# A change to a kernel

A Trainium2 kernel in raw Bass. Each change is traced through the code before it is run; then its result is given, and at the end why.

## The inputs

From the reference program:

~~~python
D_MODEL = 1024
BATCH = 1
SEQ = 256
DEPTH = 2
N_EVEN = (DEPTH + 1) // 2
N_ODD = DEPTH // 2
GLA_HEADS = 4
GLA_DK = 64
GLA_DV = 128
GLA_GATE_RANK = 16
GLA_GATE_TAU = 16.0
GLA_CHUNK = 64
DSA_HEADS = 4
DSA_HEAD_DIM = 128
IDX_HEADS = 8
IDX_DIM = 64
DSA_TOPK = 256
POOL_WINDOWS = (2, 4, 8, 16)
POOL_GROUPS = 4
POOL_CH = 128
SB_HEADS = 4
SB_HEAD_DIM = 128
BLOCK_Q = 128
ROPE_THETA = 10000.0
NORM_EPS = 1e-6
D_FF = ((8 * D_MODEL + 3 * 256 - 1) // (3 * 256)) * 256
AB_SPLITS = (GLA_HEADS * GLA_DK, GLA_HEADS * GLA_DK, GLA_HEADS * GLA_DV, GLA_GATE_RANK,
             GLA_HEADS * GLA_DV,
             DSA_HEADS * DSA_HEAD_DIM, DSA_HEADS * DSA_HEAD_DIM, DSA_HEADS * DSA_HEAD_DIM,
             IDX_HEADS * IDX_DIM, IDX_DIM, IDX_HEADS)
AB_IN = sum(AB_SPLITS)
D_MIX_AB = GLA_HEADS * GLA_DV + DSA_HEADS * DSA_HEAD_DIM
CD_SPLITS = (POOL_GROUPS * POOL_CH, SB_HEADS * SB_HEAD_DIM, SB_HEADS * SB_HEAD_DIM,
             SB_HEADS * SB_HEAD_DIM)
def setup_inputs(seed=0):
    out = dict(first_inputs(seed))
    for name, value in second_inputs(seed + 1).items():
        if name != "x":
            out[name + "_2"] = value
    return out
def setup_inputs(seed=0):
    import zlib
    import numpy as np
    out = dict(_drawn_inputs(seed))
    spreads = {}
    factors = {'gla_gate_b': 8.0,
     'dsa_q_norm': 5.413,
     'dsa_k_norm': 6.76,
     'sb_q_norm': 5.036,
     'sb_k_norm': 4.875,
     'lambda_q1_2': 6.035,
     'lambda_k1_2': 5.227,
     'lambda_q2_2': 2.91,
     'attn_subln_g_2': 4.968,
     'ffn_norm_g_2': 4.506,
     'final_norm_g_2': 2.716}
    for name, (base, spread) in spreads.items():
        noise = np.random.default_rng([zlib.crc32(name.encode()), seed]).standard_normal(out[name].shape)
        drawn = base * np.exp(spread * noise) if base else spread * noise
        out[name] = __import__('jax').numpy.asarray(drawn.astype(out[name].dtype))
    for name, factor in factors.items():
        out[name] = (out[name] * factor).astype(out[name].dtype)
    return out
~~~

## The kernel

This version passes the check below. Parts that the changes do not touch are left out, as marked.

~~~python
import math
import concourse.bass as bass
from concourse import mybir
from concourse.alu_op_type import AluOpType as ALU
F32 = mybir.dt.float32
F32R = mybir.dt.float32r
I32 = mybir.dt.int32
ACT = mybir.ActivationFunctionType
AX = mybir.AxisListType.X
T = 256
M = 16
L = T + M
D = 1024
KC = D // 128
# ... lines 15 to 21 left out
E_N = 16
CAP = 2 * L // E_N
# ... lines 24 to 74 left out
LOADS += ["q2", "k2", "v2", "cx", "cc", "cb", ("o2", 0), ("o2", 1)]
LOADS += [(x, 0, i) for i in range(3) for x in "gu"] + [("d", 0, 0)]
REFILLS = [([("d", 0, 0), ("g", 1, 0)], ("g", 0, 0)), ([("u", 1, 0), ("g", 1, 1)], ("g", 0, 1)),
           ([("u", 1, 1), ("g", 1, 2)], ("g", 0, 2)), ([("u", 1, 2)], ("d", 0, 0)), ([("g", 1, 3)], ("d", 0, 1)),
# ... lines 79 to 85 stand in the diff
    LOADS += [(x, _e, i) for i in range(4) for x in "gu" if (x, _e, i) not in BESIDE]
    LOADS += [("d", _e, i) for i in range(4) if ("d", _e, i) not in BESIDE]
PAIR_FROM = 4
PAIRED = {("u", e, i): ("g", e, i) for e in range(PAIR_FROM, E_N) for i in range(4) if (e, i) != (E_N - 1, 3)}
PAIRED.update({("d", e, i + 1): ("d", e, i) for e in range(PAIR_FROM, E_N) for i in (0, 2) if e < E_N - 1})
# ... lines 91 to 113 left out
CD_PLACES = 4
# ... lines 115 to 127 left out
def sa_done(layer, part):
    return 2 * layer + part + 2
class Use:
    def __init__(self, t, full, n, taken, before, done):
        self.t, self.full, self.n, self.taken, self.before, self.done = t, full, n, taken, before, done
    def v(self, *shape):
        a = self.t[:, 0:math.prod(shape)]
        if len(shape) == 1:
            return a
        if len(shape) == 2:
            return a.rearrange("p (a b) -> p a b", b=shape[1])
        return a.rearrange("p (a b c) -> p a b c", b=shape[1], c=shape[2])
# ... lines 140 to 151 left out
        before = self.n_taken[i]
# ... lines 153 to 162 left out
        return self.uses[key]
class Slot:
    def __init__(self, t, sem, n, prev, r=None):
        self.t, self.sem, self.n, self.prev, self.left, self.r = t, sem, n, prev, None, r
    def v(self, a, b):
# ... lines 168 to 173 stand in the diff
    def __init__(self, nc):
        with nc.sbuf_tensor("RING_R", [128, RING, SLOT], F32R) as r:
            self.r = r
        self.t = nc.alloc_sbuf_tensor("RING_T", [128, RING, SLOT], F32)
        self.sems = [nc.alloc_semaphore(f"weights{i}") for i in range(RING)]
        self.slots, n, there = {}, [0] * RING, [None] * RING
        for j, key in enumerate(LOADS):
            i = (j + 1) % RING
            head = self.slots.get(PAIRED.get(key))
# ... lines 183 to 186 left out
            n[i] += 16 * PIECES_OF.get(key, 1)
# ... lines 188 to 211 left out
SEMS = [
# ... lines 213 to 215 left out
    "topk", "state", "nsq", "norm", "logit", "soft", "softmax", "silu_g", "mix",
    "mixhi", "mixlo", "outhi", "outlo", "rawhi", "rawlo", "rawrow", "hh", "hl", "hi", "lo", "unit", "silu", "hidhi", "hid",
# ... lines 218 to 221 left out
class Kit:
    def __init__(self, nc, A, out):
        sbt = nc.alloc_sbuf_tensor
        self.A, self.out = A, out
        self.sem = {n: nc.alloc_semaphore(n) for n in SEMS}
# ... lines 227 to 246 left out
        self.ring = Ring(nc)
# ... lines 248 to 292 left out
        for x, i in BESIDE.items():
            there[i] = self.first[x] = Slot(places[i], self.sem[f"ex{i}"], there[i].n + 16 * PIECES_OF.get(x, 1), there[i])
# ... lines 295 to 308 left out
    def out_high(self, name, i):
        if name == "diff":
            return (self.split_hi[0], *self.split_hi[4:6])[i % 3].rearrange("p (a b) -> p a b", b=128)
        return self.last_unit[name == "cd"][:, OUT_PLACE[i]]
# ... lines 313 to 324 left out
        self.MIX = s.take(KC, T)
# ... lines 326 to 343 left out
        self.S = s.take(3, 2, 128)
# ... lines 345 to 372 left out
class CdViews:
    def __init__(self, s):
        self.MIX = s.take(KC, T)
# ... lines 376 to 388 left out
class DiffViews:
    def __init__(self, t, r, a, p, s, h):
        self.LM, self.RT = t.take(4), t.take(3)
        self.MIX = t.take(KC, L)
        self.OT, self.CX = self.MIX[:, 0:4, :], self.MIX[:, 4:8, :]
        self.SW = self.MIX
# ... lines 395 to 404 left out
class ExpertViews:
    def __init__(self, s):
# ... lines 407 to 411 left out
        self.OH = s.take(3, E_N * CAP)
# ... lines 413 to 418 left out
        self.OG, self.OGT, self.Y = s.take(3, E_N * 64), s.take(8, L), s.take(2, D)
# ... lines 420 to 442 left out
def pe_chunk(nc, k, key, wap, j, h, n, hn=None, busy=0):
    u = pe_bank(nc, k, key)
    pe_busy(nc, k, u, busy)
    for c in range(KC):
        if hn is not None:
            nc.tensor.wait_ge(k.sem["hn"], hn + c + 1)
        ins = nc.tensor.matmul(u.t[:, 0:n], wap[:, c, j * 128:(j + 1) * 128], h[:, c, :], start=c == 0, stop=c == KC - 1)
    ins.then_inc(u.full, 1)
    return u
# ... lines 452 to 454 left out
        ins = nc.tensor.matmul(u.t[0:m, :], h[:, c, r:r + m], wap[:, c, :], start=c == 0, stop=c == KC - 1)
# ... lines 456 to 479 left out
    nc.tensor.wait_ge(k.sem["squares"], 6 * OUT_STATS.index(name) + 6)
    nc.tensor.matmul(u.t[:, 0:L - c0], k.cc("ones"), k.H[:, 0, c0:L], start=True, stop=False)
    nc.tensor.wait_ge(k.sem["square"], SQ[name] + KC)
    nc.tensor.matmul(u.t[:, 0:L - c0], k.cc("ones"), k.H[:, KC - 1, c0:L], start=False, stop=True).then_inc(u.full, 1)
# ... lines 484 to 490 stand in the diff
    for m in range(KC):
        pe.matmul(u.t[:, 0:n], wh[:, m, :], mh[:, m, :], start=m == 0, stop=False)
        pe.matmul(u.t[:, 0:n], wh[:, m, :], ml[:, m, :], start=False, stop=False)
        ins = pe.matmul(u.t[:, 0:n], wl[:, m, :], mh[:, m, :], start=False, stop=m == KC - 1)
    ins.then_inc(u.full, 1)
    return u
def pe_out_proj(nc, k, name, mix, n, inputs=()):
    for c in range(KC):
# ... lines 499 to 501 left out
        if c in OUT_PARTS[name]:
            u = pe_out_parts(nc, k, name, c, n)
        elif c == 0 and inputs:
# ... lines 505 to 514 stand in the diff
    pe, s, v, P, ring = nc.tensor, k.sem, k.ab, k.banks, k.ring
    ones = k.cc("ones")
    pe.wait_ge(s["ones_in"], 16)
    PeStat(nc, k, "mix0", M).upto(KC)
    def ada(i, busy=4):
        w = ring["ada", 0, i]
# ... lines 521 to 564 left out
    def chunk(name, j):
        w = ring[name]
        if j == 0:
            pe.wait_ge(w.sem, w.n)
        u = pe_chunk(nc, k, (name, j), w.v(KC, 512), j, k.HX, T)
# ... lines 570 to 577 left out
        ins = pe.transpose(u.v(2, 8)[:, i, :], v.IWR[0:8, i * 128:(i + 1) * 128], k.cc("ident")[0:8, 0:8])
# ... lines 579 to 592 left out
    w = ring["gv"]
# ... lines 594 to 599 left out
    for i in range(2):
        bb = [pe_bank(nc, k, ("gla", i, par)) for par in range(2)]
        for hd in range(4):
            p, r = hd // 2, 64 * (hd % 2)
            ins = pe.matmul(bb[hd % 2].t[:, p * 128:(p + 1) * 128], KEf[r:r + 64, p, i * 128:(i + 1) * 128],
                            QEf[r:r + 64, p, i * 128:(i + 1) * 128], start=True, stop=True)
            if hd >= 2:
                ins.then_inc(bb[hd % 2].full, 1)
# ... lines 608 to 613 left out
    def score(i, grp):
        nk = 128 * (i + 1)
        bb = [pe_bank(nc, k, ("score", i, grp, par)) for par in range(2)]
        for j in range(2):
            for par in range(2):
                r = 64 * par
                ins = pe.matmul(bb[par].t[:, j * nk:(j + 1) * nk], v.IQ[r:r + 64, grp * 2 + j, i * 128:(i + 1) * 128],
                                v.IKR[r:r + 64, 0, 0:nk], start=True, stop=True)
                if j:
                    ins.then_inc(bb[par].full, 1)
# ... lines 624 to 641 left out
    bb = [pe_bank(nc, k, ("gla_o", par)) for par in range(2)]
    w = ring["dk"]
# ... lines 644 to 650 left out
    for par in range(2):
        for p in range(2):
            hd, r = 2 * p + par, 64 * par
            for i in range(2):
                o = bb[par].t[:, p * 256 + i * 128:p * 256 + i * 128 + 128]
# ... lines 656 to 660 left out
            if p == 1:
                ins.then_inc(bb[par].full, 1)
# ... lines 663 to 671 left out
    w = ring["dv"]
# ... lines 673 to 712 left out
    def last_gate(half):
        w = ring["gr"]
# ... lines 715 to 727 left out
        pe.wait_ge(P["av", i].taken, P["av", i].done)
    w = ring["abo", 0]
    pe.wait_ge(w.sem, w.n)
# ... lines 731 to 741 stand in the diff
    pe.wait_ge(w.sem, w.n)
    for c in range(4, KC):
        u = pe_out_parts(nc, k, "ab", c, T)
# ... lines 745 to 747 left out
def pe_ffn(nc, k, layer):
# ... lines 749 to 763 left out
    def gate_up_first():
        uses = [pe_bank(nc, k, ("raw", layer, n), takers=2) for n in range(4)]
        units = [unit() for _ in range(4)]
        for c in range(KC):
            pe.wait_ge(s["rawhi"], 9 * layer + c + 2)
            for u, (n, uh, ul) in zip(uses, units):
# ... lines 770 to 773 left out
        for u, (n, uh, ul) in zip(uses, units):
# ... lines 775 to 780 left out
    def gate_up(i):
        for j in range(2):
            u = pe_bank(nc, k, ("gu", layer, 2 * i + j))
            for z in range(2):
                n, uh, ul = unit()
                o = u.t[:, z * T:(z + 1) * T]
                for c in range(KC):
                    if (i, j, z) == (1, 0, 0):
                        pe.wait_ge(s["hl"], 8 * layer + c + 1)
                    wh, wl = uh[:, c * 128:(c + 1) * 128], ul[:, c * 128:(c + 1) * 128]
                    pe.matmul(o, wh, v.HH[:, 0, c, :], start=c == 0, stop=False)
                    pe.matmul(o, wh, v.HH[:, 1, c, :], start=False, stop=False)
                    ins = pe.matmul(o, wl, v.HH[:, 0, c, :], start=False, stop=c == KC - 1)
# ... lines 794 to 797 left out
    bb = []
    def down(i):
        for j in range(2):
# ... lines 801 to 803 left out
            for m in range(8):
                o = bb[m // 2].t[:, (m % 2) * T:(m % 2 + 1) * T]
                wh, wl = uh[:, m * 128:(m + 1) * 128], ul[:, m * 128:(m + 1) * 128]
                pe.matmul(o, wh, v.HR[:, f % NHD, 0, :], start=f == 0 and m % 2 == 0, stop=False, skip_group_check=True)
                pe.matmul(o, wh, v.HR[:, f % NHD, 1, :], start=False, stop=False, skip_group_check=True)
                ins = pe.matmul(o, wl, v.HR[:, f % NHD, 0, :], start=False, stop=f == 21, skip_group_check=True)
                if f == 21 and m % 2:
                    ins.then_inc(bb[m // 2].full, 1)
# ... lines 812 to 815 left out
    for i in range(1, 11):
        gate_up(i)
        if i == 1:
            bb += [pe_bank(nc, k, ("ffn", layer, j), takers=2, hold=True) for j in range(4)]
        down(i - 1)
    down(10)
def pe_cd(nc, k):
    pe, s, v, P, ring = nc.tensor, k.sem, k.cd, k.banks, k.ring
    def chunk(name, j, hn=None):
        w = ring[name]
        if j == 0:
            pe.wait_ge(w.sem, w.n)
        u = pe_chunk(nc, k, (name, j), w.v(KC, 512), j, k.HX, T, hn)
        if j == 3:
            w.left = (u.full, u.n)
    def first():
# ... lines 832 to 835 left out
        w = ring["sq"]
# ... lines 837 to 846 left out
    def by_halves(name, j):
        w, n = ring[name], CD_AT[name, j]
        u = pe_bank(nc, k, (name, j))
        wh, wl = v.UH[:, n % CD_PLACES], w.out(w.r, j)
        pe.wait_ge(s["xlo"], KC)
        pe.wait_ge(s["cdlo"], n + 1)
        for m in range(KC):
            pe.matmul(u.t[:, 0:T], wh[:, m, :], v.XH[:, m, :], start=m == 0, stop=False)
            pe.matmul(u.t[:, 0:T], wh[:, m, :], v.XL[:, m, :], start=False, stop=False)
            ins = pe.matmul(u.t[:, 0:T], wl[:, m, :], v.XH[:, m, :], start=False, stop=m == KC - 1)
# ... lines 857 to 859 left out
    def rows_by_halves(i):
        w = ring["sv"]
        wh, wl = ring["sk"].r.rearrange("p (k n) -> p k n", n=512), w.r.rearrange("p (k n) -> p k n", n=512)
        u = pe_bank(nc, k, ("sv", i))
        for c in range(KC):
            pe.wait_ge(s["cdlo"], CD_AT["sv", c // 2] + 1)
            xh, xl = v.XH[:, c, 128 * i:128 * i + 128], v.XL[:, c, 128 * i:128 * i + 128]
            pe.matmul(u.t[:, :], xh, wh[:, c, :], start=c == 0, stop=False)
            pe.matmul(u.t[:, :], xh, wl[:, c, :], start=False, stop=False)
            ins = pe.matmul(u.t[:, :], xl, wh[:, c, :], start=False, stop=c == KC - 1)
# ... lines 870 to 889 left out
    after = k.cc("after")
# ... lines 891 to 912 left out
def pe_diff(nc, k):
    pe, s, v, P, ring = nc.tensor, k.sem, k.diff, k.banks, k.ring
# ... lines 915 to 928 left out
    def first():
# ... lines 930 to 933 left out
        units = [parts("q2", j) for j in range(4)]
# ... lines 935 to 949 left out
    def chunk(name, j):
        u = pe_bank(nc, k, (name, j))
        uh, ul = parts(name, j)
        for c in range(KC):
            wh, wl = uh[:, c * 128:(c + 1) * 128], ul[:, c * 128:(c + 1) * 128]
# ... lines 955 to 964 left out
    def rows(i):
        r, m = TILES[i]
        u = pe_bank(nc, k, ("v2", i))
        for z in range(4):
            uh, ul = parts("v2", z)
            for c in (2 * z, 2 * z + 1):
                o, x, y = u.t[0:m, :], v.HH[:, c, r:r + m], v.HL[:, c, r:r + m]
                wh, wl = uh[:, (c % 2) * 512:(c % 2 + 1) * 512], ul[:, (c % 2) * 512:(c % 2 + 1) * 512]
# ... lines 973 to 1046 left out
def pe_experts(nc, k):
    pe, s, v, P, ring = nc.tensor, k.sem, k.ex, k.banks, k.ring
# ... lines 1049 to 1055 left out
        ins = pe.matmul(u.t[o:o + n, 0:L], k.HWC[:, a:a + n], k.X[:, c, :], start=c < 4, stop=c >= 4)
# ... lines 1057 to 1068 left out
        ins = pe.matmul(u.t[0:m, i:i + 1], k.H[:, KC - 1, r:r + m], ones[:, 0:1], start=False, stop=True, skip_group_check=True)
# ... lines 1070 to 1075 left out
        ins = pe.matmul(u.v(3, 16)[0:m, i, :], v.LG[:, r:r + m], v.SEL, start=True, stop=True)
# ... lines 1077 to 1089 left out
        ins = pe.transpose(u.t[:, r:r + m], v.AFF[0:m, i, 0:1].to_broadcast([m, 128]), ident[0:m, 0:m])
# ... lines 1091 to 1094 left out
        ins = pe.transpose(u.t[0:16, r:r + m], v.AFF[0:m, i, :], ident[0:m, 0:m])
# ... lines 1096 to 1126 left out
    def pick(e, half):
        u = pe_bank(nc, k, ("picks", e, half), takers=2)
        for i, (r, m) in enumerate(TILES):
            pe.wait_ge(s["onehot"], i + 4)
            for q in range(2):
                o = 512 * half + 256 * q
                ins = pe.matmul(u.t[64 * q:64 * q + CAP, 0:256], v.OH[0:m, i, e * CAP:(e + 1) * CAP],
                                v.FT[0:m, i, o:o + 256], start=i == 0, stop=i == 2)
        ins.then_inc(u.full, 1)
    def turn_picks(e, half):
        t = P["picks", e, half]
        for q in range(2):
            u, r = pe_bank(nc, k, ("turned", e, 2 * half + q)), 64 * q
            if q == 0:
                pe_busy(nc, k, u, 1 if (e, half) == (0, 0) else 0)
                pe.wait_ge(t.taken, t.done)
            for c in range(2):
                o = 256 * half + 128 * c
                ins = pe.transpose(u.v(2, CAP)[:, c, :], v.XT[r:r + CAP, o:o + 128], ident[r:r + CAP, r:r + CAP])
            ins.then_inc(u.full, 1)
# ... lines 1147 to 1152 left out
    def gate_up(e, i):
# ... lines 1154 to 1156 left out
        pieces = (e, i) == (E_N - 1, 3)
# ... lines 1158 to 1161 left out
        for c in range(KC):
            if (e, i) == (0, 0) and c == 1:
                turn_picks(0, 1)
# ... lines 1165 to 1172 left out
            if c + 1 in PIECES.get(("g", e, i), ())[1:-1]:
# ... lines 1174 to 1183 left out
    def down(e, i, u):
        w = k.weight_at("d", e, i)
        pieces = e == E_N - 1 and i >= 2
# ... lines 1187 to 1190 left out
        for c in range(4):
            if pieces and (i == 3 or c % 2 == 0):
                pe.wait_ge(s[f"last{c // 2 if i == 2 else 2 + c}"], 16)
            hs = v.HD[e % 2][:, 4 * i + c, :]
# ... lines 1195 to 1201 stand in the diff
            w.left = (s["edown"], 3 * e + i + 1)
        else:
            ins.then_inc(u.full, 1)
            w.left = (u.full, u.n)
# ... lines 1206 to 1219 left out
    def combine_last():
        t = P["eo", E_N - 1]
# ... lines 1222 to 1229 left out
    turn_picks(0, 0)
    for e in range(E_N):
# ... lines 1232 to 1236 left out
        for i in range(1, 4):
            if e == E_N - 1 and i < 3:
# ... lines 1239 to 1242 left out
            if (e, i) == (0, 2):
                ranks()
            turn_hidden(e, i - 1)
# ... lines 1246 to 1259 stand in the diff
    pe_ab(nc, k)
    pe_ffn(nc, k, 0)
    pe_cd(nc, k)
# ... lines 1263 to 1268 left out
def act_out(nc, u, dst, src, f=ACT.Copy, **kw):
# ... lines 1270 to 1294 left out
def act_swap(nc, k, dst, src, rows):
    for z in range(0, 128, 2 * rows):
        nc.scalar.activation(dst[z:z + rows], src[z + rows:z + 2 * rows], ACT.Copy).then_inc(k.sem["swap"], 1)
        nc.scalar.activation(dst[z + rows:z + 2 * rows], src[z:z + rows], ACT.Copy).then_inc(k.sem["swap"], 1)
# ... lines 1299 to 1303 left out
        nc.scalar.activation(h, h, ACT.Identity, bias=k.shift(layer, 0)[:, c:c + 1]).then_inc(k.sem["hn"], 1)
def act_ab(nc, k, high):
# ... lines 1306 to 1442 left out
    for i in (1, 0):
        act_out(nc, P["av", i], v.MIX[:, 4:8, i * 128:(i + 1) * 128], P["av", i].v(4, 128))
# ... lines 1445 to 1451 left out
    act_mix_high(nc, k, "ab", v.MIX, 4, 5, 6, 7)
    act.wait_ge(s["mix"], 1)
    act_mix_high(nc, k, "ab", v.MIX, 0, 1, 2, 3)
# ... lines 1455 to 1458 left out
def act_mix_high(nc, k, name, mix, *chunks):
    mh, ml = k.mix_parts(name)
    for c in chunks:
        nc.scalar.activation(mh[:, c, :], mix[:, c, :], ACT.Copy).then_inc(k.sem["mixhi"], 1)
def act_out_high(nc, k, name, i):
    c, n = OUT_PARTS[name][i], OUT_HIGH[name]
    w = k.out_weights(name, c)
    nc.scalar.wait_ge(w.sem, w.n)
    if i >= n:
# ... lines 1468 to 1474 stand in the diff
def act_raw(nc, k, layer, name, high):
    act, s, v = nc.scalar, k.sem, k.ffn[layer]
    act.wait_ge(s["sa"], sa_done(layer, 1))
    act.activation(v.RAW[:, 0, :, T:T + 2], bc(k.shift(layer, 1).rearrange("p (a b) -> p a b", b=1), KC, 2), ACT.Copy).then_inc(s["rawhi"], 1)
    for c in range(KC):
# ... lines 1480 to 1485 left out
        act.activation(v.RAW[:, 0, c, 0:T], k.X[:, c, M:L], ACT.Copy,
                       scale=k.SA[:, 2 * layer + 1, c:c + 1]).then_inc(s["rawhi"], 1)
class ActHigh:
    def __init__(self, nc, k, layer):
        self.nc, self.k, self.layer, self.n = nc, k, layer, 0
    def upto(self, n):
        nc, k, layer = self.nc, self.k, self.layer
        v = k.ffn[layer]
        while self.n < min(n, NUNIT):
            kind, i, j, z = UNITS[self.n]
            w, o = k.ring[kind, layer, i], v.UN[:, self.n % NU, 0, :]
# ... lines 1497 to 1500 left out
            if kind == "up":
                nc.scalar.activation(o.rearrange("p (k n) -> p k n", k=KC), w.up()[:, :, z, j * 128:(j + 1) * 128],
                                     ACT.Copy).then_inc(k.sem["hi"], 1)
            else:
                nc.scalar.activation(o, w.v(2, 1024)[:, j, :], ACT.Copy).then_inc(k.sem["hi"], 1)
            self.n += 1
class ActSplit:
    def __init__(self, nc, k):
        self.nc, self.k, self.n = nc, k, 0
    def upto(self, n):
        nc, k = self.nc, self.k
        while self.n < n:
            name, z = SPLIT_UNITS[self.n]
            w = k.ring[name]
# ... lines 1515 to 1518 left out
            nc.scalar.activation(k.split_hi[self.n % NSPLIT], w.t[:, z * 1024:(z + 1) * 1024], ACT.Copy).then_inc(k.sem["split_hi"], 1)
            self.n += 1
def act_ffn(nc, k, layer, high, split):
# ... lines 1522 to 1531 left out
    for i in range(12):
        if i < 11:
            for j in range(2):
# ... lines 1535 to 1539 left out
                if f < 2:
                    for n in (2 * f, 2 * f + 1):
                        u = P["raw", layer, n]
                        act.wait_ge(u.taken, u.done - 1)
                        act.activation(v.RB[:, n, :], u.t[:, T:T + 1], ACT.Copy).then_inc(u.taken, 1)
# ... lines 1545 to 1567 left out
def act_scaled(nc, k):
    act, s, v, P = nc.scalar, k.sem, k.cd, k.banks
    act.wait_ge(s["sa"], sa_done(1, 0))
    act.activation(v.XA[:, :, T:T + 1], k.shift(1, 0).rearrange("p (a b) -> p a b", b=1), ACT.Copy).then_inc(s["xa"], 1)
    for c in range(KC):
        u = P["ffn", 0, c // 2]
        act.wait_ge(u.taken, u.done - 1 + c % 2)
        act.activation(v.XA[:, c, 0:T], k.X[:, c, M:L], ACT.Copy, scale=k.SA[:, 2, c:c + 1]).then_inc(s["xa"], 1)
        act_square(nc, k, M, c)
def act_gained(nc, k):
    act, s, v, P = nc.scalar, k.sem, k.diff, k.banks
    def gained(c):
        u = P["ffn", 1, c // 2]
        act.wait_ge(u.taken, u.done - 1 + c % 2)
        act.activation(v.HH[:, c, :], k.X[:, c, :], ACT.Copy, scale=k.vv("mix2", c, c + 1)).then_inc(s["dhh"], 1)
# ... lines 1583 to 1587 left out
def act_cd(nc, k, high):
# ... lines 1589 to 1595 left out
    def high_of(name, j):
        w, n = k.ring[name], CD_AT[name, j]
        act.wait_ge(w.sem, w.n)
        if name == "sv":
# ... lines 1600 to 1602 left out
            act.activation(k.ring["sk"].r[:, a:b], w.t[:, a:b], ACT.Copy).then_inc(s["cdhi"], 1)
# ... lines 1604 to 1607 left out
        act.activation(v.UH[:, n % CD_PLACES], w.out(w.t, j), ACT.Copy).then_inc(s["cdhi"], 1)
    high_of("sk", 1)
    high_of("sk", 2)
    for j in range(4):
        u = P["sq", j]
        act.wait_ge(u.taken, u.done - 1)
        act.activation(v.QB[:, j, :], u.t[:, T:T + 1], ACT.Copy).then_inc(u.taken, 1)
# ... lines 1615 to 1645 left out
    for hd in range(4):
        u = P["z", hd]
        act.wait_ge(u.full, u.n)
        act.activation(v.Z[:, hd, :], u.t[:, 0:384], ACT.Copy, scale=128.0 ** -0.5).then_inc(s["sabs"], 1)
# ... lines 1650 to 1673 left out
def act_diff(nc, k, split):
# ... lines 1675 to 1725 left out
    act.activation(v.RT[:, 0:2], u.t[:, 0:2], ACT.Copy).then_inc(s["rooted_t"], 1)
    act.activation(v.RT[0:16, 2:3], u.t[0:16, 2:3], ACT.Copy).then_inc(u.taken, 1)
# ... lines 1728 to 1782 left out
def act_experts(nc, k):
# ... lines 1784 to 1800 left out
    def pick(e):
        for half in range(2):
            u = P["picks", e, half]
            act_out(nc, u, v.XT[0:CAP, 256 * half:256 * half + 256], u.t[0:CAP, 0:256])
# ... lines 1805 to 1813 left out
    for e in range(E_N):
# ... lines 1815 to 1833 left out
        act.activation(v.Y[r:r + CAP, g % 2, 0:512], u.t[0:CAP, :], ACT.Copy).then_inc(u.taken, 1)
# ... lines 1835 to 1919 left out
def dve_ada_sums(nc, k, n):
    layer, i = ADAS[n]
    w = k.ring["ada", layer, i]
# ... lines 1923 to 1929 left out
def dve_mod(nc, k, n):
# ... lines 1931 to 1934 left out
    k.ring["ada", layer, i].left = (k.sem["mod"], n + 1)
# ... lines 1936 to 1940 left out
def dve_adjusted(nc, k, layer, part):
    nc.vector.wait_ge(k.sem["mod"], max(ADA_AT[layer, 6 * part + 2], ADA_AT[layer, 6 * part + 3]) + 1)
    w = k.vv("ffn_norm" if part else "mix_norm", layer * 8, layer * 8 + 8)
    nc.vector.scalar_tensor_tensor(out=k.SA[:, 2 * layer + part, :], in0=k.MOD[:, layer, 24 * part + 8:24 * part + 16], scalar=1.0,
                                   in1=w, op0=ALU.add, op1=ALU.mult).then_inc(k.sem["sa"], 1)
    nc.vector.wait_ge(k.sem["sa"], sa_done(layer, part))
# ... lines 1947 to 1955 left out
                                       op0=ALU.mult, op1=ALU.mult).then_inc(k.sem["hn"], 1)
# ... lines 1957 to 1968 left out
def dve_mix_low(nc, k, name, mix, *chunks):
    mh, ml = k.mix_parts(name)
    for n, c in enumerate(chunks):
        nc.vector.wait_ge(k.sem["mixhi"], MIX_AT[name] + n + 1)
        nc.vector.tensor_tensor(ml[:, c, :], mix[:, c, :], mh[:, c, :].bitcast(F32), ALU.subtract).then_inc(k.sem["mixlo"], 1)
def dve_out_low(nc, k, name, i):
# ... lines 1975 to 1981 stand in the diff
    nc.vector.scalar_tensor_tensor(out=v.RAW[:, 1, c, 0:T], in0=k.X[:, c, M:L], scalar=k.SA[:, 2 * layer + 1, c:c + 1],
                                   in1=v.RAW[:, 0, c, 0:T].bitcast(F32), op0=ALU.mult, op1=ALU.subtract).then_inc(s["rawlo"], 1)
def dve_out_proj(nc, k, name, n, c0, gate, stat, low=None):
    layer = {"ab": 0, "cd": 1}.get(name)
    if layer is not None:
# ... lines 1987 to 1989 left out
        nc.vector.tensor_tensor(v.RAW[:, 1, :, T:T + 2], bc(k.shift(layer, 1).rearrange("p (a b) -> p a b", b=1), KC, 2),
                                v.RAW[:, 0, :, T:T + 2].bitcast(F32), ALU.subtract).then_inc(s["rawlo"], 1)
# ... lines 1992 to 2003 left out
def dve_ab(nc, k, low):
# ... lines 2005 to 2017 left out
    for i in range(4):
        p = 2.0 ** (2 - 9 * (i + 1))
        part = math.floor(rest / p) * p if i < 3 else rest
        rest -= part
        dve.wait_ge(s["angle"], 5 + i)
        dve.scalar_tensor_tensor(out=an, in0=kk, scalar=-part, in1=an, op0=ALU.mult, op1=ALU.add).then_inc(s["angle"], 1)
# ... lines 2024 to 2067 left out
    dve.tensor_tensor(v.GA, v.GA, v.GT, ALU.subtract).then_inc(s["gate_d"], 1)
# ... lines 2069 to 2071 left out
    dve.tensor_tensor(v.E1, v.BT, bc(v.BT[:, :, 31:32], 8, 64), ALU.subtract).then_inc(s["decay_d"], 1)
    dve.tensor_tensor(v.E3, bc(v.BT[:, :, 63:64], 8, 64), v.BT, ALU.subtract).then_inc(s["decay_d"], 1)
# ... lines 2074 to 2180 left out
    dve.tensor_tensor(v.MIX[:, 0:4, :].rearrange("p a b -> p (a b)"), OTf, flat(v.RL), ALU.mult).then_inc(s["mix"], 1)
    dve.wait_ge(s["mix"], 1)
# ... lines 2183 to 2188 left out
class DveLow:
    def __init__(self, nc, k, layer):
        self.nc, self.k, self.layer, self.n = nc, k, layer, 0
    def upto(self, n):
        nc, k, layer = self.nc, self.k, self.layer
        v = k.ffn[layer]
        while self.n < min(n, NUNIT):
# ... lines 2196 to 2198 left out
            if kind == "up":
                hi, lo = (x.rearrange("p (k n) -> p k n", k=KC) for x in (hi, lo))
                nc.vector.tensor_tensor(lo, w.up()[:, :, z, j * 128:(j + 1) * 128], hi.bitcast(F32), ALU.subtract).then_inc(k.sem["lo"], 1)
            else:
                nc.vector.tensor_tensor(lo, w.v(2, 1024)[:, j, :], hi.bitcast(F32), ALU.subtract).then_inc(k.sem["lo"], 1)
            self.n += 1
            w.left = (k.sem["lo"], layer * NUNIT + self.n)
class DveSplit:
    def __init__(self, nc, k):
        self.nc, self.k, self.n = nc, k, 0
    def upto(self, n):
        nc, k = self.nc, self.k
        while self.n < n:
# ... lines 2212 to 2214 left out
            nc.vector.tensor_tensor(w.r[:, a:b], w.t[:, a:b], k.split_hi[self.n % NSPLIT].bitcast(F32),
                                    ALU.subtract).then_inc(k.sem["split_lo"], 1)
            self.n += 1
def dve_ffn(nc, k, layer, low, split):
# ... lines 2219 to 2228 left out
    for c in range(KC):
        dve.wait_ge(s["hh"], 8 * layer + c + 1)
        dve.scalar_tensor_tensor(out=v.HH[:, 1, c, :], in0=k.H[:, c, M:L], scalar=sb[:, c:c + 1],
                                 in1=v.HH[:, 0, c, :].bitcast(F32), op0=ALU.add, op1=ALU.subtract).then_inc(s["hl"], 1)
# ... lines 2233 to 2235 left out
    for i in range(12):
        if i < 11:
            for j in range(2):
# ... lines 2239 to 2262 left out
                dve.tensor_tensor(v.HR[:, f % NHD, 1, :], v.HF[:, f % 2, :], v.HR[:, f % NHD, 0, :].bitcast(F32),
                                  ALU.subtract).then_inc(s["hid"], 1)
# ... lines 2265 to 2283 left out
def dve_cd(nc, k, low):
# ... lines 2285 to 2292 left out
    def low_of(name, j):
        w, n = k.ring[name], CD_AT[name, j]
        dve.wait_ge(s["cdhi"], n + 1)
        if name == "sv":
            a, b = 1024 * j, 1024 * j + 1024
            dve.tensor_tensor(w.r[:, a:b], w.t[:, a:b], k.ring["sk"].r[:, a:b].bitcast(F32), ALU.subtract).then_inc(s["cdlo"], 1)
            return
        dve.tensor_tensor(w.out(w.r, j), w.out(w.t, j), v.UH[:, n % CD_PLACES].bitcast(F32), ALU.subtract).then_inc(s["cdlo"], 1)
# ... lines 2301 to 2306 left out
    for c in range(KC):
        dve.wait_ge(s["xhi"], c + 1)
        dve.tensor_tensor(v.XL[:, c, :], k.HX[:, c, :], v.XH[:, c, :].bitcast(F32), ALU.subtract).then_inc(s["xlo"], 1)
# ... lines 2310 to 2332 left out
    for hd in range(4):
        dve.wait_ge(s["sabs"], 3 * hd + 3)
        dve.scalar_tensor_tensor(out=v.LB[:, hd, :], in0=v.Z[:, hd, :], scalar=0.0, in1=v.AB[:, hd, :], op0=ALU.min,
                                 op1=ALU.subtract).then_inc(s["lsig"], 1)
        dve.wait_ge(s["lsig"], 4 * hd + 1)
        dve.tensor_tensor(v.Z[:, hd, :], v.LB[:, hd, :], v.Z[:, hd, :], ALU.subtract).then_inc(s["lsig"], 1)
# ... lines 2339 to 2344 left out
    for hd in range(4):
# ... lines 2346 to 2351 left out
        dve.tensor_tensor(x, x, v.U[:, hd, M:L], ALU.subtract).then_inc(s["pool"], 1)
# ... lines 2353 to 2361 left out
def dve_diff(nc, k, split):
    dve, s, v, P = nc.vector, k.sem, k.diff, k.banks
    LM = v.LM
    def low(c):
# ... lines 2366 to 2368 left out
        dve.scalar_tensor_tensor(out=v.HL[:, c, :], in0=k.X[:, c, :], scalar=k.vv("mix2", c, c + 1), in1=v.HH[:, c, :].bitcast(F32),
                                 op0=ALU.mult, op1=ALU.subtract).then_inc(s["dhl"], 1)
# ... lines 2371 to 2387 left out
    dve.scalar_tensor_tensor(out=LM[:, 0:1], in0=LM[:, 2:3], scalar=LAM0, in1=LM[:, 3:4], op0=ALU.add, op1=ALU.subtract).then_inc(s["lam_d"], 1)
# ... lines 2389 to 2397 left out
    def attend(hd):
# ... lines 2399 to 2407 left out
        for i, (r, m) in enumerate(TILES):
# ... lines 2409 to 2419 left out
            dve.scalar_tensor_tensor(out=P0[0:m, i, :], in0=P0[0:m, i, :], scalar=sm[0:m, i, 0:1], in1=P1[0:m, i, :],
                                     op0=ALU.mult, op1=ALU.subtract).then_inc(s["asoft"], 1)
    def subln(hd):
# ... lines 2423 to 2428 left out
        dve.tensor_tensor(v.MIX[:, hd, :], o, m[:, 1, 0:L], ALU.mult).then_inc(s["onorm"], 1)
# ... lines 2430 to 2451 left out
    def convolved(j):
# ... lines 2453 to 2455 left out
        dve.tensor_tensor(v.MIX[:, 4 + j, :], u.t[:, 0:L], v.CX[:, j, :], ALU.mult).then_inc(u.taken, 1)
# ... lines 2457 to 2501 left out
def dve_experts(nc, k):
# ... lines 2503 to 2533 left out
        ins = dve.scalar_tensor_tensor(out=out[0:m, :], in0=u.t[0:m, 0:r + m], scalar=v.AFF[0:m, i, 0:1],
                                       in1=not_after[0:m, L - r:L + m], op0=ALU.is_equal, op1=ALU.mult, accum_out=upto[0:m, i:i + 1])
# ... lines 2536 to 2574 left out
    def pick(e):
        for half in range(2):
            take_pick(e, half)
# ... lines 2578 to 2748 left out
def pool_experts(nc, k):
# ... lines 2750 to 2760 left out
    for i, (r, m) in enumerate(TILES):
        o = v.OH[0:m, i, :].rearrange("p (e s) -> p e s", s=CAP)
        af = v.AFF[0:m, i, :].rearrange("p (e a) -> p e a", a=1).to_broadcast([m, E_N, CAP])
# ... lines 2764 to 2769 left out
def sp_weight(nc, k, key, src):
    w = k.ring[key]
    if w.prev is not None:
        nc.sync.wait_ge(*w.prev.left)
    nc.sync.dma_start(w.t[:, 0:src.shape[1]], src).then_inc(w.sem, 16)
def sync_program(nc, k):
    sp, s, A, P = nc.sync, k.sem, k.A, k.banks
    def ada(layer, *tiles):
        for i in tiles:
            sp_weight(nc, k, ("ada", layer, i), A["ada_w"][layer, i])
    def ffn(layer):
        for key in ffn_loads(layer, EXTRA[layer]):
# ... lines 2782 to 2784 left out
            else:
                sp_weight(nc, k, key, A["ffn_w1" if kind == "up" else "ffn_w2"][layer, i])
    sp.dma_start(k.C8, A["c_cols"]).then_inc(s["cols_in"], 16)
    sp.dma_start(k.ab.POS, A["pos"].broadcast_to([128, T])).then_inc(s["pos"], 16)
    sp.dma_start(k.C[:, 0:CFIRST], A["consts"][:, 0:CFIRST]).then_inc(s["ones_in"], 16)
    sp.dma_start(k.X[:, :, :], A["xt"].rearrange("p (k t) -> p k t", k=KC)).then_inc(s["x"], 16)
    ada(0, 2)
    sp.dma_start(k.VC[:, 0:VN], A["vecs"]).then_inc(s["vecs"], 16)
    ada(0, 0)
    sp.dma_start(k.ab.WN, A["narrow"].rearrange("p (k t) -> p k t", k=KC)).then_inc(s["narrow"], 16)
    ada(0, 3, 1)
    sp.dma_start(k.GUP[:, :], A["gup"]).then_inc(s["gup"], 16)
    w_in = A["ab_w_in"]
    sp.dma_start(k.C[:, CFIRST:CN], A["consts"][:, CFIRST:CN]).then_inc(s["consts"], 16)
    sp_weight(nc, k, "iq", w_in[0])
    sp_weight(nc, k, "gqk", w_in[1])
    sp.dma_start(k.CB[:, :], A["c"].broadcast_to([128, D])).then_inc(s["cond_in"], 16)
    ada(0, 4)
    sp_weight(nc, k, "gv", w_in[2])
    sp.dma_start(k.CL[:, :], A["later"]).then_inc(s["later"], 16)
    sp.dma_start(k.WS[:, :, :], A["small"].rearrange("p (k t) -> p k t", k=KC)).then_inc(s["small"], 16)
    ada(0, 5, 6)
    sp_weight(nc, k, "dq", w_in[3])
    ada(0, 7)
    sp_weight(nc, k, "dk", w_in[4])
    ada(0, 8)
    sp_weight(nc, k, "dv", w_in[5])
    ada(0, 9)
    sp_weight(nc, k, "gr", w_in[6])
    for i in range(2):
        sp_weight(nc, k, ("abo", i), A["ab_w_out"][i])
    ffn(0)
    sp_weight(nc, k, "sq", A["cd_w_in"][0])
    sp_weight(nc, k, "sk", A["cd_w_in"][1])
    sp_weight(nc, k, "su", A["cd_w_in"][2])
    sp_weight(nc, k, "sv", A["cd_w_in"][3])
    for i in range(2):
        sp_weight(nc, k, ("cdo", i), A["cd_w_out"][i])
    u = P["rms", "mix1"]
    sp.wait_ge(u.full, u.n)
    sp.dma_start(k.cd.PW, A["pool_w"].rearrange("g c d -> c g d")).then_inc(s["poolw"], 16)
    ffn(1)
    for i, key in enumerate(("q2", "k2", "v2", "cx", "cc", "cb")):
        sp_weight(nc, k, key, A["w_in_2"][i])
    for i in range(2):
        sp_weight(nc, k, ("o2", i), A["w_out_2"][i])
    def part(x, e, i):
        if x == "d":
            return A["w_down_2"][e, i // 2][:, SLOT * (i % 2):SLOT * (i % 2 + 1)]
        return A["w_gate_up_2"][e, i][:, SLOT * (x == "u"):SLOT * (x == "u") + SLOT]
    for i in range(2):
        for x in "gu":
            sp_weight(nc, k, (x, 0, i), part(x, 0, i))
    def beside(n, *waits):
        (x, e, i), w = list(k.first.items())[n]
        for y in waits:
# ... lines 2841 to 2851 stand in the diff
    used = 0
    for tiles, left in REFILLS:
        for a, b in zip(PIECES[left], PIECES[left][1:]):
            used += b < KC
            for x, e, i in tiles:
                w = k.weight_at(x, e, i)
                if b < KC:
                    sp.wait_ge(s["first_used"], used)
                else:
                    sp.wait_ge(*w.prev.left)
                o, p = SLOT // KC * a, SLOT // KC * b
                sp.dma_start(w.t[:, o:p], part(x, e, i)[:, o:p]).then_inc(w.sem, 16)
    def beside_ring(x, e, i):
        w = k.weight_at(x, e, i)
        sp.wait_ge(*w.prev.left)
        sp.dma_start(w.t, part(x, e, i)).then_inc(w.sem, 16)
    def pair_ring(x, e, i):
        head, tail = k.ring[x, e, i], k.ring[("u", e, i) if x == "g" else ("d", e, i + 1)]
        sp.wait_ge(*head.prev.left)
        sp.wait_ge(*tail.prev.left)
        src = A["w_gate_up_2"][e, i] if x == "g" else A["w_down_2"][e, i // 2]
        sp.dma_start(flat(k.ring.pair((x, e, i))), src).then_inc(head.sem, 16)
    heads = set(PAIRED.values())
    for e in range(E_N):
        if e:
            for i in range(4):
                for x in "gu":
# ... lines 2879 to 2882 left out
                    elif (x, e, i) not in PIECES_OF and (x, e, i) != ("u", E_N - 1, 3):
                        beside_ring(x, e, i)
        if e == 5:
            sp.wait_ge(*k.first["g", 3, 0].left)
            sp.dma_start(k.CB[:, :], A["fin"].broadcast_to([128, D])).then_inc(s["fin_in"], 16)
        if e == E_N - 1:
            w = k.ring["u", e, 3]
            sp.wait_ge(*w.prev.left)
            for c in range(2):
                a, b = 2 * D * c, 2 * D * (c + 1)
                sp.dma_start(w.t[:, a:b], part("u", e, 3)[:, a:b]).then_inc(s[f"lastu{c}"], 16)
        for i in range(4):
            if ("d", e, i) in heads:
                pair_ring("d", e, i)
            elif e and (e < E_N - 1 or i < 2) and ("d", e, i) not in PIECES_OF and ("d", e, i) not in PAIRED:
                beside_ring("d", e, i)
    for i, n, first in ((2, 2, 0), (3, 4, 2)):
        w = k.ring["d", E_N - 1, i]
        sp.wait_ge(*w.prev.left)
        for c in range(n):
            a, b = SLOT // n * c, SLOT // n * (c + 1)
            sp.dma_start(w.t[:, a:b], part("d", E_N - 1, i)[:, a:b]).then_inc(s[f"last{first + c}"], 16)
    od, XF = k.out.rearrange("(i t) f -> t i f", t=128), k.ex.XF
    for i in range(2):
        sp.wait_ge(s["final_d"], i + 1)
        sp.dma_start(od[:, i, 0:512], XF[:, i, 0:512]).then_inc(s["out"], 16)
        sp.wait_ge(s["final_a"], i + 1)
        sp.dma_start(od[:, i, 512:1024], XF[:, i, 512:1024]).then_inc(s["out"], 16)
    sp.wait_ge(s["out"], 64)
# ... lines 2912 to 2947 left out
def kernel(**inputs):
# ... lines 2949 to 2956 left out
    def columns(a, starts, n=512):
        a = a.reshape(*a.shape[:-2], -1, 128, a.shape[-1])
        return np.stack([np.moveaxis(a[..., c:c + n], -3, -2) for c in starts], -4).reshape(*a.shape[:-3], len(starts), 128, -1)
    def units(a):
        return a.reshape(-1, 128, KC, 4, 128).swapaxes(2, 3).reshape(-1, 128, SLOT)
# ... lines 2962 to 2979 left out
    w = g["ab_w_in"][0]
    narrow = np.concatenate([w[:, 1024:1040], np.zeros((D, 16), np.float32), w[:, 3664:3672], np.zeros((D, 24), np.float32), w[:, 3600:3664]], 1)
    ada = g["ada_w"].reshape(2, D, 12, 4, 128).transpose(0, 2, 4, 3, 1).reshape(2, 12, 128, SLOT).copy()
    ada[0, 0:4] = columns(g["ada_w"][0], range(0, 2048, 512))
    arrays = {
        "consts": constants(CONSTS), "later": constants(LATER),
        "vecs": np.concatenate([v[n] for n, _ in VECS], 1),
        "xt": xt,
        "pos": g["positions"].reshape(1, T),
        "narrow": narrow.reshape(KC, 128, NARROW).transpose(1, 0, 2).reshape(128, KC * NARROW),
# ... lines 2990 to 3000 stand in the diff
    nc = _bacc.Bacc("TRN2", target_bir_lowering=False, num_devices=1, dynamic_dma_scratch_size=1024)
    maps, args = {}, {}
    for name, a in arrays.items():
        a = np.ascontiguousarray(a)
# ... lines 3005 to 3011 left out
~~~

## The check

Each version is built for the chip and then run in the instruction-level simulator with its race detector on. The run must end, and the outputs must be finite and agree with the reference within bounds. A version can fail by a data race, a semaphore race, a deadlock, NaN or inf, wrong values, a read of memory that it has not written, or a refusal by the build. The simulator fills memory that was never written with NaN and refuses most reads of bytes that still belong to an earlier tile. The race detector takes semaphore waits and drains, with what follows from them, as order. Queue order serves between TensorE's matmuls and transposes, except in the row-tile case below; on another engine it does not order a compute instruction's write after an earlier compute instruction's read, whatever the distance. It also counts as data races, when nothing orders them, two engines on one PSUM bank and 32-partition quadrant, reads included; two matmuls from different row tiles of one tiling mode into one bank and quadrant; and two Pool instructions in which different Q7 cores both read or both write the same 16 partitions, the cores being counted from each operand's start partition. A wait on an engine's compute instruction covers its earlier compute instructions. Most reads of SBUF or PSUM bytes last written under another tensor's name are refused, padding included.

## Change 1, to the kernel above

~~~diff
--- before.py
+++ after.py
@@ -79,7 +79,9 @@
            ([("u", 1, 3)], ("d", 0, 2)), ([("d", 1, 0)], ("d", 0, 3)), ([("d", 1, 1), ("d", 1, 2)], ("g", 1, 0))]
 PIECES = {x: (0, 4, 8) for _, x in REFILLS}
 PIECES["g", 0, 0] = (0, 1, 2, 4, 6, 8)
+PIECES["d", 0, 0] = (0, 2, 4, 8)
 PIECES_OF = {y: len(PIECES[x]) - 1 for tiles, x in REFILLS for y in tiles}
+PIECES_OF.update({("g", 0, 2): 4, ("u", 0, 2): 4})
 BESIDE = {("g", 1, 3): 3, ("u", 1, 3): 2, ("d", 1, 0): 4}
 BESIDE.update({("g", 2, 1): 3, ("u", 2, 1): 2, ("g", 2, 2): 4, ("g", 3, 0): 3, ("u", 3, 0): 2, ("g", 3, 1): 4})
 for _e in range(1, E_N):
@@ -168,6 +170,8 @@
         return self.t[:, 0:a * b].rearrange("p (a b) -> p a b", b=b)
     def out(self, t, c):
         return t.rearrange("p (a b) -> p a b", b=512)[:, :, c % 4 * 128:c % 4 * 128 + 128]
+    def cut(self, t, c):
+        return t.rearrange("p (z a b) -> p z a b", a=KC, b=128)[:, c % 4]
     def up(self):
         return self.t.rearrange("p (k u f) -> p k u f", k=KC, u=2)
 class Ring:
@@ -484,7 +488,7 @@
 def pe_out_parts(nc, k, name, c, n):
     i, w, pe = OUT_PARTS[name].index(c), k.out_weights(name, c), nc.tensor
     u = pe_bank(nc, k, (name, "out", c))
-    wh, wl = k.out_high(name, i), w.out(w.r, c)
+    wh, wl = k.out_high(name, i), w.cut(w.r, c)
     mh, ml = k.mix_parts(name)
     pe.wait_ge(k.sem["mixlo"], MIX_AT[name] + KC)
     pe.wait_ge(k.sem["outlo"], OUT_AT[name] + i + 1)
@@ -505,10 +509,10 @@
             u = pe_bank(nc, k, (name, "out", c))
             for m, x in enumerate(inputs):
                 nc.tensor.wait_ge(x.taken, x.done)
-                ins = nc.tensor.matmul(u.t[:, 0:n], w.v(KC, 512)[:, m, 0:128], mix[:, m, :], start=m == 0, stop=m == KC - 1)
+                ins = nc.tensor.matmul(u.t[:, 0:n], w.cut(w.t, 0)[:, m, :], mix[:, m, :], start=m == 0, stop=m == KC - 1)
             ins.then_inc(u.full, 1)
         else:
-            u = pe_chunk(nc, k, (name, "out", c), w.v(KC, 512), c % 4, mix, n)
+            u = pe_chunk(nc, k, (name, "out", c), w.cut(w.t, c), 0, mix, n)
         if c % 4 == 3:
             w.left = (u.full, u.n)
 def pe_ab(nc, k):
@@ -731,11 +735,11 @@
     bb = [pe_bank(nc, k, ("ab", "out", j)) for j in range(4)]
     for j in range(4):
         for c in range(4, KC):
-            pe.matmul(bb[j].t[:, 0:T], w.v(KC, 512)[:, c, j * 128:(j + 1) * 128], v.MIX[:, c, :], start=c == 4, stop=False)
+            pe.matmul(bb[j].t[:, 0:T], w.cut(w.t, j)[:, c, :], v.MIX[:, c, :], start=c == 4, stop=False)
     pe.wait_ge(s["mix"], 1)
     for j in range(4):
         for c in range(4):
-            ins = pe.matmul(bb[j].t[:, 0:T], w.v(KC, 512)[:, c, j * 128:(j + 1) * 128], v.MIX[:, c, :], start=False, stop=c == 3)
+            ins = pe.matmul(bb[j].t[:, 0:T], w.cut(w.t, j)[:, c, :], v.MIX[:, c, :], start=False, stop=c == 3)
         ins.then_inc(bb[j].full, 1)
     w.left = (bb[3].full, bb[3].n)
     w = ring["abo", 1]
@@ -1195,7 +1199,7 @@
             first, end = i == 0 and c == 0, i == 3 and c == 3
             pe.matmul(u.t[0:CAP, :], hs, w.v(4, 1024)[:, c, 0:512], start=first, stop=end)
             ins = pe.matmul(u.t[64:64 + CAP, :], hs, w.v(4, 1024)[:, c, 512:1024], start=first, stop=end)
-            if e == 0 and c == 1:
+            if 2 * c + 2 in PIECES.get(("d", e, i), ())[1:-1]:
                 ins.then_inc(s["first_used"], 1)
         if i < 3:
             ins.then_inc(s["edown"], 1)
@@ -1246,14 +1250,19 @@
         u = pe_bank(nc, k, ("eo", e), takers=2, hold=True)
         down(e, 0, u)
         turn_hidden(e, 3)
-        if e < E_N - 1:
+        if 0 < e < E_N - 1:
             pick(e + 1, 0)
             pick(e + 1, 1)
         for i in range(1, 4):
             down(e, i, u)
+            if e == 0 and i < 3:
+                pick(1, i - 1)
             if i == 2 and e < E_N - 1:
                 turn_picks(e + 1, 0)
-                turn_picks(e + 1, 1)
+                if e:
+                    turn_picks(e + 1, 1)
+        if e == 0:
+            turn_picks(1, 1)
         P.drop(("eo", e))
     combine_last()
 def tensor_program(nc, k):
@@ -1468,7 +1477,7 @@
         p = i - n if name == "diff" else OUT_PLACE.index(OUT_PLACE[i])
         u = k.banks[name, "out", OUT_PARTS[name][p]]
         nc.scalar.wait_ge(u.full, u.n)
-    nc.scalar.activation(k.out_high(name, i), w.out(w.t, c), ACT.Copy).then_inc(k.sem["outhi"], 1)
+    nc.scalar.activation(k.out_high(name, i), w.cut(w.t, c), ACT.Copy).then_inc(k.sem["outhi"], 1)
 def act_out_next(nc, k, name, c):
     if (name, c) in OUT_NEXT:
         act_out_high(nc, k, name, OUT_NEXT[name, c])
@@ -1975,7 +1984,7 @@
     c = OUT_PARTS[name][i]
     w = k.out_weights(name, c)
     nc.vector.wait_ge(k.sem["outhi"], OUT_AT[name] + i + 1)
-    nc.vector.tensor_tensor(w.out(w.r, c), w.out(w.t, c), k.out_high(name, i).bitcast(F32), ALU.subtract).then_inc(k.sem["outlo"], 1)
+    nc.vector.tensor_tensor(w.cut(w.r, c), w.cut(w.t, c), k.out_high(name, i).bitcast(F32), ALU.subtract).then_inc(k.sem["outlo"], 1)
 def dve_raw_low(nc, k, layer, c):
     s, v = k.sem, k.ffn[layer]
     nc.vector.wait_ge(s["rawhi"], 9 * layer + c + 2)
@@ -2841,11 +2850,18 @@
             sp.wait_ge(*y)
         sp.dma_start(w.t, part(x, e, i)).then_inc(w.sem, 16)
     out = [(P["diff", "out", c].full, P["diff", "out", c].n) for c in range(KC)]
+    def quarter(x, i):
+        w, c = k.ring[x, 0, 2], i if x == "g" else 4 + i
+        sp.wait_ge(*out[c])
+        sp.dma_start(w.t[:, 1024 * i:1024 * i + 1024], part(x, 0, 2)[:, 1024 * i:1024 * i + 1024]).then_inc(w.sem, 16)
     beside(1, out[0])
     beside(2)
-    sp_weight(nc, k, ("g", 0, 2), part("g", 0, 2))
+    for i in range(4):
+        quarter("g", i)
+    quarter("u", 0)
     beside(0, out[5])
-    sp_weight(nc, k, ("u", 0, 2), part("u", 0, 2))
+    for i in range(1, 4):
+        quarter("u", i)
     beside(3, out[7], (s["routed"], 2))
     u = P["rms", "ffn2"]
     beside(4, (u.full, u.n))
@@ -2990,11 +3006,11 @@
         "small": g["w_router_2"][0].reshape(KC, 128, SMALL).transpose(1, 0, 2).reshape(128, KC * SMALL),
         "gup": np.concatenate([g["gla_gate_up"][0], g["gla_gate_b"], np.zeros((15, 256), np.float32)], 0),
         "c": g["c"], "c_cols": cols(g["c"]), "fin": g["final_norm_g_2"].reshape(1, D), "ada_w": ada,
-        "ab_w_in": columns(w, (3088, 0, 512, 1552, 2064, 2576, 1040)), "ab_w_out": columns(g["ab_w_out"][0], (0, 512)),
-        "cd_w_in": columns(g["cd_w_in"][0], (512, 1024, 0, 1536)), "cd_w_out": columns(g["cd_w_out"][0], (0, 512)),
+        "ab_w_in": columns(w, (3088, 0, 512, 1552, 2064, 2576, 1040)), "ab_w_out": units(columns(g["ab_w_out"][0], (0, 512))),
+        "cd_w_in": columns(g["cd_w_in"][0], (512, 1024, 0, 1536)), "cd_w_out": units(columns(g["cd_w_out"][0], (0, 512))),
         "pool_w": g["pool_w"][0], "ffn_w1": halves(g["ffn_w1"]), "ffn_w2": rows(g["ffn_w2"], 2),
         "w_in_2": np.concatenate([units(columns(w2, (0, 512))), columns(w2, (1024,)), units(columns(w2, (1536, 2560, 2048)))]),
-        "w_out_2": columns(g["w_out_2"][0], (0, 512)),
+        "w_out_2": units(columns(g["w_out_2"][0], (0, 512))),
         "w_gate_up_2": np.concatenate([columns(g[n][0], range(0, FE, 512)) for n in ("w_gate_2", "w_up_2")], 3),
         "w_down_2": rows(g["w_down_2"][0], 4).reshape(E_N, 2, 2, 128, SLOT).swapaxes(2, 3).reshape(E_N, 2, 128, 2 * SLOT),
     }
~~~

### Trace

1. Hunks in the diff's order.
- `PIECES["d", 0, 0]` becomes (0, 2, 4, 8); `PIECES_OF` gives 4 to ("g",0,2) and ("u",0,2). Touches slot counts and `first_used`.
- New `Slot.cut`: view (z a b), a = 8, b = 128, index c % 4.
- `pe_out_parts`, `pe_out_proj`, `pe_ab`: out-projection weights read through `cut`.
- `down`: the `first_used` increment now follows `PIECES`.
- Expert 0: `pick(1, *)` and `turn_picks(1, 1)` move later on TensorE.
- `act_out_high`, `dve_out_low`: `cut` on `w.t` and `w.r`.
- Sync: `quarter` replaces two whole-slot loads with eight quarter loads.
- Host: `units(...)` around the three out-projection weights.

2. Host layout against `cut`. `columns(a, (0, 512))` on a [1024, 1024] weight gives (2, 128, 4096), per partition ordered (k 8, n 512). `units` reshapes to (2, 128, 8, 4, 128), swaps axes 2 and 3, and yields (z 4, k 8, 128). `cut(t, c)` has z stride 1024, a stride 128, so element (c % 4, m, b) is weight row chunk m, column 128(c % 4)+b. Chunk c = 0 reads bytes 0:4096 of a partition, c = 3 reads elements 3072:4096, c = 5 (slot 1, z = 1) reads 1024:2048. The values match the former `v(KC,512)[:, m, j*128:...]`.

3. Is any printed reader left on the old view? `pe_chunk(..., w.cut(w.t, c), 0, mix, n)` slices `wap[:, c, 0:128]`, the full width of the cut. The `inputs` branch reads `cut(w.t, 0)[:, m, :]`, shape [128, 128]. `pe_ab` reads `cut(w.t, j)[:, c, :]` in both loops. Remaining uses of `out` are `by_halves`, `high_of` and `low_of`, whose source `cd_w_in` is still plain `columns`. The tails of `pe_cd` and `pe_diff` are left out; the printed helpers serve them.

4. Shapes and legality of the split. `out_high` gives [128, 8, 128], and `cut` gives [128, 8, 128]. The ScalarE copy and the VectorE subtraction keep SBUF operands with dim 0 as the partitions. VectorE writes `w.r` cut over exactly the bytes it reads through `w.t`, fp32-sized with two tensor inputs; the Trainium skill's VectorE page allows such an op no two-port mode, so the half-splitting hazard does not apply. TensorE reads `wl` under the same name `w.r` that VectorE wrote.

5. Which slot do the quarters fill? The count of slots is not printed as a number, but the refill list fixes it. From q2 as 0, o2 parts are at 6 and 7, g00 at 8, g02 at 12, u02 at 13, d00 at 14. d00 refills g00, a distance of 6. So g02 follows ("o2",0), and u02 follows ("o2",1).

6. Can a quarter overwrite weights still in use? `quarter("g", i)` waits `out[i]`, then writes 1024i:1024i+1024, which is the cut z = i of part 0. For i = 0 that is after chunk 0's last matmul, for i = 3 after chunk 3. `quarter("u", i)` waits `out[4+i]`; i = 0 waits chunk 4, i = 3 chunk 7. A chunk by parts also has ScalarE and VectorE users: VectorE waits `outhi`, TensorE waits `outlo`, and `full` comes from the last matmul. All three are therefore finished with that cut. ScalarE reading the cut of a later chunk touches other bytes. The old column layout would have raced here, since each 128-column group was strewn over the slot; steps 2 and 3 show it is gone.

7. Slot semaphore. Each quarter adds 16, four give 64, and `n[i] += 16 * PIECES_OF.get(key, 1)` adds 64. Question: may ScalarE still be at `wait_ge(w.sem, w.n)` for a later chunk of part 0 while quarter 0 increments? The quarter starts only after chunk 0 finished, which itself needed the part's load. So `w.n` was already reached by the load alone, and no quarter can be the one that meets that wait. The waits for g02 and u02 are in left-out lines; `w.n` carries the new total. The Trainium skill's DMA page warns that partial counts of overlapping DMAs name no particular data; a wait on the sum of all four avoids that.

8. Sync order. The waits run out[0], (beside 2), out[0], 1, 2, 3, out[4], out[5] for beside(0), out[5], 6, 7. Chunks are issued in order 0 to 7 by `for c in range(KC)`, and none needs these loads. Before, beside(0) followed the wait for part 0 (chunk 3); that remains implied. beside(3) still follows chunk 7.

9. `first_used`. Sync counts interior cuts: g00 has 1, 2, 4, 6 (used 1 to 4), g01 5, g02 6, d00 7 and 8, d01 9, d02 10, d03 11, g10 12. TensorE in `down(0,0)`: c = 0 gives 2 in (2, 4), count 7; c = 1 gives 4, count 8; c = 2 gives 6, none; c = 3 gives 8, excluded by `[1:-1]`. For d01 only c = 1 (value 4) increments, likewise d02 and d03. For e > 0 the `get` returns () and nothing is added. Gate (1,0) makes the twelfth.

10. Refill of d00's slot by u12. Piece one writes 0:1024 after count 7, and `w.v(4,1024)[:, 0, :]` is exactly 0:1024, both halves of columns; the increment sits on the second matmul, and the TensorE page states matmuls complete in program order. Piece two writes 1024:2048 after count 8, c = 1. Piece three writes 2048:4096 after `prev.left`, edown 1. Three DMAs, 48 in `n`, agree.

11. TensorE order for expert 0. New: down 0, turn_hidden 3, down 1, pick(1,0), down 2, pick(1,1), turn_picks(1,0), down 3, turn_picks(1,1), drop. `down` takes no new bank, as it gets `u`. The sequence of `pe_bank` calls is still eo, hidden, picks 0, picks 1, turned 0..3, all before `P.drop`, so banks and counts are the same as before.

12. Can the later picks deadlock? down(0,1) and down(0,2) need the transposed hidden blocks 1 and 2, whose transposes were issued in the gate loop, before any pick of expert 1. down(0,3) stays after both picks, so its hidden block may be evacuated on either side of the pick copies. Their weights d01 to d03 come from the beside loads, whose printed waits are out chunks, `routed` and the ffn2 statistic, none of them picks. The consumer loop is partly left out. For experts 1 onwards the order is unchanged.

13. Does a wait on eo 0 now prove too little? It formerly covered turn_picks(1,1). The bytes at risk are XT, overwritten by the pick copies of expert 2. Those wait for `picks` 2 full, issued after turn_picks(1,1) on TensorE, so the transposes' reads are covered. The turned banks carry their own `full`. turn_picks(1,1) still precedes gate_up(1,0).

14. Weighing. The riskiest new access is the quarter DMA into a slot whose other quarters are still being split and multiplied. It is closed by `sp.wait_ge(*out[c])` together with the `cut` layout. The moved picks keep the bank order, and the piece counts agree at both ends. Remaining doubt is in unseen readers of out weights and the consumer order for expert 0. The forecast is a pass.

Verdict before the run: it passes the check (chance of passing: 88 in 100).

### Result

The version passed the check. It also gave the right result on a Trainium2 chip.

## Why change 1 passed

A near version failed with a data race:

~~~text
RaceCondition: Single-core race (core 0)
WRITE(RING_R) without proper synchronization with prior op READ(RING_T) which is PE instruction #2132, but this WRITE is only synchronized with PE instructions through #2129.
Prior Instruction I-2493 :  PE Matmult wait:S[hn]>=11 out=[dt.float32@P5_set:[[512, 128], [1, 256]]] in=[dt.float32@HWC_set+560:[[4096, 128], [1, 256]], dt.float32@RING_T_set+5120:[[24576, 128], [1, 128]]] start_tensor_calc=False stop_tensor_calc=False tile_size=(128, 128) tile_position=(0, 0) 
[cut]
~~~

From that version to this one (the hunks that bear on the fault; 5 others are left out):

~~~diff
--- before.py
+++ after.py
@@ -170,4 +170,6 @@
         return self.t[:, 0:a * b].rearrange("p (a b) -> p a b", b=b)
     def out(self, t, c):
+        return t.rearrange("p (a b) -> p a b", b=512)[:, :, c % 4 * 128:c % 4 * 128 + 128]
+    def cut(self, t, c):
         return t.rearrange("p (z a b) -> p z a b", a=KC, b=128)[:, c % 4]
     def up(self):
~~~

The easiest break was the new weight view reaching loads whose host layout did not change. `cd_w_in` stays plain `columns(...)`, ordered (k, 512), while the out-projection weights are now `units(...)`, ordered (z, k, 128). This version keeps `out` with `b=512` for `by_halves`, `high_of` and `low_of`, and gives only the out-projections `cut`.

The near version put the z view into `out` itself. Its message names a TensorE read at `RING_T_set+5120`, 128 wide, after `hn` >= 11. A row of 24576 is six slots of 4096, so 5120 is slot 1, element 1024. In `wap[:, c, j * 128:(j + 1) * 128]` that is c = 2, j = 0, which agrees with `hn + c + 1` if `hn` is 8. A z view of chunk 1 covers elements 1024:2048 of the slot, which include the bytes of that read. The unordered RING_R write is likely the subtraction in `low_of` for chunk 1; the message does not name it. With `b=512`, chunk 1 takes columns 128:256 of each k block, apart from chunk 0's, so no wait is needed.

The rule comes from the message and the check: in SBUF, a write after another engine's read needs a wait covering that read, or disjoint bytes. The quarter loads are kept right by `sp.wait_ge(*out[c])` with contiguous cuts.

The trace in hindsight. Step 3 decided it: it found `by_halves`, `high_of` and `low_of` still on `out`, with `cd_w_in` in plain columns. Step 6 closed the quarter loads. The counts hold: `first_used` reaches 7 and 8 in `down(0, 0)`, 9 to 11 in the next three, and 12 in `gate_up(1, 0)`; the three pieces of ('u', 1, 2) that refill d00's slot give 48, and each quartered tile 64. Step 5 inferred six slots, which the message's 24576 / 4096 bears out. Steps 7, 12 and 13 rested partly on left-out lines: the waits on `w.n`, the source of d01 to d03, and the consumer loop for expert 0. The pass settles those doubts for the simulator's check, and the chip run also gave the right result.

To carry over. When a weight's host layout and its on-chip view change together, list every user of that view helper and match each to its own array's layout: a view of the wrong layout can also overlap bytes another engine still reads, so a race may appear before wrong values.
